# A change to a kernel

A Trainium2 kernel in Tile. Each change is traced through the code before it is run; then its result is given, and at the end why.

## The inputs

From the reference program:

~~~python
D_MODEL = 1024
BATCH = 1
SEQ = 256
DEPTH = 1
GLA_HEADS = 4
GLA_DK = D_MODEL // 2 // GLA_HEADS
GLA_DV = D_MODEL // GLA_HEADS
GLA_QK_W = GLA_HEADS * GLA_DK
GLA_V_W = GLA_HEADS * GLA_DV
GLA_GATE_RANK = 16
GLA_GATE_NORMALIZER = 16.0
GLA_LOG_GATE_MIN = -0.5
GLA_CHUNK = 64
SWA_HEADS = 8
SWA_KV_HEADS = 2
SWA_HEAD_DIM = 128
SWA_Q_W = SWA_HEADS * SWA_HEAD_DIM
SWA_KV_W = SWA_KV_HEADS * SWA_HEAD_DIM
SWA_WINDOW = 128
SWA_BLOCK = 128
ROPE_THETA = 10000.0
D_FF = -(-8 * D_MODEL // (3 * 256)) * 256
NORM_EPS = 1e-6
IN_SPLITS = (GLA_QK_W, GLA_QK_W, GLA_V_W, GLA_V_W, GLA_GATE_RANK, GLA_GATE_RANK,
             SWA_Q_W, SWA_KV_W, SWA_KV_W, D_MODEL, D_MODEL)
D_IN = sum(IN_SPLITS)
DEPTH_2 = 2
MLA_HEADS = 4
QK_NOPE = 128
QK_ROPE = 64
V_HEAD = 128
Q_RANK = 384
KV_RANK = 256
Q_BLOCK = 128
HG_HEADS = 4
HG_KEY = 128
HG_VAL = 128
HG_CHUNK = 64
MLA_WIDTH = MLA_HEADS * V_HEAD
HG_WIDTH = HG_HEADS * HG_VAL
HG_FDIM = HG_HEADS * HG_KEY
DENSE_FF = 2816
TOP_K = 2
def setup_inputs(seed=0):
    out = dict(first_inputs(seed))
    for name, value in second_inputs(seed + 1).items():
        if name != "x":
            out[name + "_2"] = value
    return out
def setup_inputs(seed=0):
    import zlib
    import numpy as np
    out = dict(_drawn_inputs(seed))
    spreads = {}
    factors = {'gla_gate_bias_fwd': 4.422,
     'gla_gate_bias_bwd': 2.817,
     'gla_out_norm_g': 3.125,
     'swa_q_norm_g': 3.329,
     'swa_k_norm_g': 4.454,
     'swa_sinks': 8.0,
     'q_a_norm_2': 5.192,
     'kv_a_norm_2': 4.609,
     'hg_lower_bounds_2': 8.0,
     'hg_out_norm_2': 4.821,
     'ffn_norm_2': 3.601}
    for name, (base, spread) in spreads.items():
        noise = np.random.default_rng([zlib.crc32(name.encode()), seed]).standard_normal(out[name].shape)
        drawn = base * np.exp(spread * noise) if base else spread * noise
        out[name] = __import__('jax').numpy.asarray(drawn.astype(out[name].dtype))
    for name, factor in factors.items():
        out[name] = (out[name] * factor).astype(out[name].dtype)
    return out
~~~

## The kernel

This version passes the check below. Parts that the changes do not touch are left out, as marked.

~~~python
import math
from contextlib import ExitStack
import numpy as np
import concourse.bass as bass
import concourse.tile as tile
from concourse import mybir
from concourse._compat import with_exitstack
F32 = mybir.dt.float32
F32R = mybir.dt.float32r
I32 = mybir.dt.int32
U32 = mybir.dt.uint32
AF = mybir.ActivationFunctionType
ALU = mybir.AluOpType
AX = mybir.AxisListType
PSUM = bass.MemoryType.PSUM
P = 128
T = 256
NT = 2
D = 1024
KD = D // P
D_FF = 2816
EXPERT_FF = 3584
NE = 8
EPS = 1e-6
NEG = -1e30
MAGIC = 12582912.0
AHEAD = 3
EARLY = 2
RAW_BUFS, RAW2_BUFS, HI_BUFS, T4_BUFS, OHT_BUFS = 6, 6, 4, 17, 2
def _layout(parts):
    off, table = 0, {}
    for name, width in parts:
        table[name] = (off, width)
        off += width
    return table, off
C0, C0W = _layout([("ident", 128), ("ones", 128)])
C1, C1W = _layout([("rot", 128), ("glam", 128), ("sw0", 256), ("sw1", 256), ("cos", 256), ("sin", 256)])
C2, C2W = _layout([("rot2", 128), ("dup", 128), ("duprot", 128), ("mla", 128), ("hgm", 1024), ("invf", 1),
                   ("sgn", 1)])
C3, C3W = _layout([("tri", 128), ("slots", 256), ("low", 64)])
def _constants():
    f = np.float32
# ... lines 43 to 46 left out
    def put(c, table, name, value):
        o, w = table[name]
        c[: value.shape[0], o:o + w] = value
# ... lines 50 to 61 left out
    put(c1, C1, "cos", np.tile(np.cos(ang), (2, 1)).astype(f))
# ... lines 63 to 80 left out
    put(c2, C2, "invf", np.tile(inv2, 4)[:, None])
    put(c2, C2, "sgn", np.where(i % 64 < 32, -1.0, 1.0).astype(f)[:, None])
    put(c3, C3, "tri", (i[:, None] < i[None, :]).astype(f))
    put(c3, C3, "slots", np.tile(np.arange(1, 257, dtype=f), (P, 1)))
    e = np.arange(NE)
    put(c3, C3, "low", np.tile((e[None, :] < e[:, None]).astype(f).reshape(1, -1), (P, 1)))
    return {"c0": c0, "c1": c1, "c2": c2, "c3": c3}
def _bcast(ap, n):
    return bass.AP(tensor=ap.tensor, offset=ap.offset, ap=[[0, P], [1, n]])
@with_exitstack
def tile_kernel(ctx: ExitStack, tc: tile.TileContext, a: dict, out: bass.AP, dbg=None, upto=99):
    nc = tc.nc
    dbg = dbg or {}
    def dump(name, ap):
        if name in dbg:
            nc.sync.dma_start(dbg[name], ap)
    top = ctx.enter_context(tc.tile_pool(name="top", bufs=1))
    rawp = ctx.enter_context(tc.tile_pool(name="rawp", bufs=RAW_BUFS))
    hip = ctx.enter_context(tc.tile_pool(name="hip", bufs=HI_BUFS))
    small = ctx.enter_context(tc.tile_pool(name="small", bufs=3))
    c0 = top.tile([P, C0W], F32, name="c0")
    nc.sync.dma_start(c0, a["c0"])
    ident = c0[:, 0:128]
    ones = c0[:, 128:256]
    mhalf = top.tile([P, 8], F32, name="mhalf")
    nc.gpsimd.memset(mhalf, -0.5)
    raw_pools = [(rawp, "raw")]
    raw_turn = [0]
    def load(src, k0, kt, c, n, pieces=None):
        pool, tag = raw_pools[raw_turn[0] % len(raw_pools)]
        raw_turn[0] += 1
        raw = pool.tile([P, 2048], F32, tag=tag, name="raw")
        rv = raw[:, :kt * n].rearrange("p (k n) -> p k n", n=n)
        o = 0
        for pc, pw in pieces or [(c, n)]:
            nc.sync.dma_start(rv[:, :, o:o + pw],
                              src[k0 * P:(k0 + kt) * P, pc:pc + pw].rearrange("(k p) n -> p k n", p=P))
            o += pw
        return raw
    def part_of(raw, k0, j, m, n):
        hi = hip.tile([P, 1024], F32R, tag="hi", name="hi")[:, :m * n]
        rj = raw[:, j * n:(j + m) * n]
        lo = hip.tile([P, 1024], F32R, tag="lo", name="lo")[:, :m * n]
        nc.scalar.copy(hi, rj)
        nc.vector.tensor_sub(lo, rj, hi.bitcast(F32))
        return k0 + j, m, hi.rearrange("p (k n) -> p k n", n=n), lo.rearrange("p (k n) -> p k n", n=n)
    def unit(src, k0, kt, c, n, pieces=None):
        raw = load(src, k0, kt, c, n, pieces)
        step = max(1, 1024 // n)
        return [part_of(raw, k0, j, min(step, kt - j), n) for j in range(0, kt, step)]
    def mm(o, w, v, start, stop):
        nc.tensor.matmul(o, w, v, start=start, stop=stop, skip_group_check=True)
    def feat(ps, x, src, c, widths, K, step=4, in_turn=False):
        xh, xl = x
        n = sum(widths)
        for u0 in range(0, K, step):
            for k0, m, hi, lo in unit(src, u0, min(step, K - u0), c, n):
                blocks, o = [], 0
                for f, w in enumerate(widths):
                    blocks.append((f, w, slice(o, o + w)))
                    o += w
                for group in [[b] for b in blocks] if in_turn else [blocks]:
                    for f, w, fs in group:
                        for k in range(k0, k0 + m):
                            mm(ps[:w, f, :], hi[:, k - k0, fs], xh[:, k, :], k == 0 and f % 2 == 0, False)
                            mm(ps[:w, f, :], hi[:, k - k0, fs], xl[:, k, :], False, False)
                    for f, w, fs in group:
                        for k in range(k0, k0 + m):
                            mm(ps[:w, f, :], lo[:, k - k0, fs], xh[:, k, :], False, k == K - 1)
    def tok_part(o, x, t, part, first, last, cs=slice(None)):
        xh, xl = x
        k0, m, hi, lo = part
        ts = slice(t * P, (t + 1) * P)
        for k in range(k0, k0 + m):
            nc.tensor.matmul(o, xh[:, k, ts], hi[:, k - k0, cs], start=first and k == k0, stop=False)
            nc.tensor.matmul(o, xl[:, k, ts], hi[:, k - k0, cs], start=False, stop=False)
        for k in range(k0, k0 + m):
            nc.tensor.matmul(o, xh[:, k, ts], lo[:, k - k0, cs], start=False, stop=last and k == k0 + m - 1)
    def tok(ps, x, src, c, n, K, step=4):
        for u0 in range(0, K, step):
            for part in unit(src, u0, min(step, K - u0), c, n):
                for t in range(NT):
                    tok_part(ps[:, t, :n], x, t, part, part[0] == 0, part[0] + part[1] == K)
    def rsqrt_of(v, n, y=None):
        if y is None:
            y = small.tile([P, 8], F32, tag="ry", name="ry")[:, :n]
        nc.gpsimd.tensor_tensor(y, v, mhalf[:, :n], op=ALU.pow)
        return y
    def rsqrt(ss, n, dim):
        v = small.tile([P, 8], F32, tag="rv", name="rv")[:, :n]
        nc.gpsimd.tensor_scalar(v, ss, 1.0 / dim, EPS, op0=ALU.mult, op1=ALU.add)
        return rsqrt_of(v, n)
    def split(pool_tiles, src, s=None):
        hi, lo = pool_tiles
        nc.scalar.copy(hi, src)
        nc.vector.tensor_sub(lo, src, hi.bitcast(F32))
    c3 = top.tile([P, C3W], F32, name="c3")
    wr = top.tile([P, KD, NE], F32, name="wr")
    lg = top.tile([P, NT, NE], F32, name="lg")
    grows = top.tile([48, P], F32, name="grows")
    nc.sync.dma_start(grows[0:8, :], a["norm_mix_g"].rearrange("o (k p) -> (o k) p", p=P))
    x = top.tile([P, NT, D], F32, name="x")
    x_in = a["x"].rearrange("b (t p) d -> p (b t) d", p=P)
    for h in range(2):
        for t in range(NT):
            hs = slice(h * 512, (h + 1) * 512)
            nc.sync.dma_start(x[:, t, hs], x_in[:, t, hs])
    nc.sync.dma_start(grows[8:16, :], a["norm_ffn_g"].rearrange("o (k p) -> (o k) p", p=P))
    nc.sync.dma_start(grows[16:32, :], a["mix_norm_2"].rearrange("l (k p) -> (l k) p", p=P))
    nc.sync.dma_start(grows[32:48, :], a["ffn_norm_2"].rearrange("l (k p) -> (l k) p", p=P))
    xtp = ctx.enter_context(tc.tile_pool(name="xtp", bufs=1))
    xT = xtp.tile([P, KD, T], F32, tag="xT", name="xT")
    gcol = top.tile([P, 48], F32, name="gcol")
    out_v = out.rearrange("b (t p) d -> p (b t) d", p=P)
    with ExitStack() as dense:
        t4p = dense.enter_context(tc.tile_pool(name="t4p", bufs=T4_BUFS))
        wkp = dense.enter_context(tc.tile_pool(name="wkp", bufs=4))
        acc = dense.enter_context(tc.tile_pool(name="acc", bufs=2, space=PSUM))
        pap = dense.enter_context(tc.tile_pool(name="pap", bufs=4, space=PSUM))
        def t4(name, dt=F32):
            return t4p.tile([P, 1024], dt, tag="t4", name=name)
        def pa():
            return pap.tile([P, 512], F32, tag="pa", name="pa")
        def accum():
            return acc.tile([P, 1024], F32, tag="acc", name="accum")
        def feat_acc():
            return accum().rearrange("p (f t) -> p f t", t=T)
        def tok_acc():
            return accum().rearrange("p (t n) -> p t n", t=NT)
        class HL:
            def __init__(self, parts):
                self.parts = parts
            def __getitem__(self, key):
                p, k, s = key
                return self.parts[k // 4][p, k % 4, s]
        class Norm:
            def __init__(self, n):
                self.g = 8 * n
                self.hi = [t4("nh", F32R).rearrange("p (k t) -> p k t", t=T) for _ in range(2)]
                self.lo = [t4("nl", F32R).rearrange("p (k t) -> p k t", t=T) for _ in range(2)]
                self.part = wkp.tile([P, 2, T], F32, tag="nsq", name="nsq", bufs=1)
                self.rt = small.tile([P, NT], F32, tag="nrt", name="nrt")
                self.rb = wkp.tile([P, T], F32, tag="nrb", name="nrb", bufs=2)
                self.xT = HL(self.hi), HL(self.lo)
            def block(self, k):
                g = gcol[:, self.g + k:self.g + k + 1]
                hi, lo = self.hi[k // 4][:, k % 4, :], self.lo[k // 4][:, k % 4, :]
                nc.scalar.activation(hi, xT[:, k, :], AF.Copy, scale=g)
                nc.vector.scalar_tensor_tensor(lo, xT[:, k, :], g, hi.bitcast(F32), op0=ALU.mult, op1=ALU.subtract)
            def squares(self, j):
                sq = t4("sq").rearrange("p (k t) -> p k t", t=T)
                nc.scalar.activation(sq, xT[:, 4 * j:4 * j + 4, :], AF.Square, scale=1.0 / 32.0)
                nc.vector.reduce_sum(self.part[:, j, :], sq.rearrange("p k t -> p t k"), axis=AX.X)
            def finish(self):
                ps = pa()
                for t in range(NT):
                    for j in range(2):
                        nc.tensor.matmul(ps[:, t:t + 1], self.part[:, j, t * P:(t + 1) * P], ones[:, 0:1],
                                         start=j == 0, stop=j == 1)
                v = small.tile([P, NT], F32, tag="nv", name="nv")
                nc.vector.tensor_scalar(v, ps[:, 0:NT], EPS, None, op0=ALU.add)
                rsqrt_of(v, NT, self.rt)
                bcast_free(self.rb, self.rt)
            def rbb(self, n):
                return self.rb[:, None, :].to_broadcast([P, n, T])
        def bcast_free(dst, cols_):
            diag = wkp.tile([P, NT, P], F32, tag="w2", name="diag")
            prb = pa()
            for t in range(NT):
                nc.vector.tensor_scalar(diag[:, t, :], ident, cols_[:, t:t + 1], None, op0=ALU.mult)
            nc.tensor.matmul(prb[:, :T], ones, diag.rearrange("p t q -> p (t q)"), start=True, stop=True)
            nc.scalar.copy(dst, prb[:, :T])
        def residual(ps, j, nt):
            for i in range(2):
                k = 4 * j + 2 * i
                nc.vector.tensor_add(xT[:, k:k + 2, :], xT[:, k:k + 2, :], ps[:, 2 * i:2 * i + 2, :])
                nt.block(k)
                nt.block(k + 1)
            nt.squares(j)
        def ffn(nt, w_gate, w_up, cg, cu, w_down, nxt):
            po = [pa().rearrange("p (f t) -> p f t", t=T) for _ in range(4)]
            blocks = [(f, min(512, D_FF - f)) for f in range(0, D_FF, 512)]
            pend = None
            def down(b):
                f0, w, hh, hl = b
                for u0 in range(0, w // P, 2):
                    k0 = f0 // P + u0
                    parts = unit(w_down, k0, 2, 0, D)
                    end = k0 + 2 == D_FF // P
                    order = [(p, f) for f in range(KD) for p in parts] if end else \
                        [(p, f) for p in parts for f in range(KD)]
                    for (k, _, hi, lo), f in order:
                        o, fs, kk = po[f // 2][:, f % 2, :], slice(f * P, (f + 1) * P), k - f0 // P
                        mm(o, hi[:, 0, fs], hh[:, kk, :], k == 0 and f % 2 == 0, False)
                        mm(o, hi[:, 0, fs], hl[:, kk, :], False, False)
                        mm(o, lo[:, 0, fs], hh[:, kk, :], False, k + 1 == D_FF // P)
                        if k + 1 == D_FF // P and f % 2:
                            nc.vector.tensor_add(xT[:, f - 1:f + 1, :], xT[:, f - 1:f + 1, :], po[f // 2])
                            nxt.block(f - 1)
                            nxt.block(f)
                            if f % 4 == 3:
                                nxt.squares(f // 4)
            for f0, w in blocks:
                nf = w // P
                step = 4 if nf == 4 else 8
                pg = feat_acc()
                feat(pg, nt.xT, w_gate, cg + f0, [P] * nf, KD, step)
                sg = t4("sg").rearrange("p (f t) -> p f t", t=T)[:, :nf, :]
                nc.vector.tensor_tensor(sg, pg[:, :nf, :], nt.rbb(nf), op=ALU.mult)
                nc.scalar.activation(sg, sg, AF.Silu)
                hd = t4("hd").rearrange("p (f t) -> p f t", t=T)[:, :nf, :]
                nc.gpsimd.tensor_tensor(hd, sg, nt.rbb(nf), op=ALU.mult)
                pu = feat_acc()
                feat(pu, nt.xT, w_up, cu + f0, [P] * nf, KD, step)
                nc.vector.tensor_mul(hd, hd, pu[:, :nf, :])
                hh = t4("hh", F32R).rearrange("p (f t) -> p f t", t=T)
                hl = t4("hl", F32R).rearrange("p (f t) -> p f t", t=T)
                split((hh[:, :nf, :], hl[:, :nf, :]), hd)
                if pend is not None:
                    down(pend)
                pend = (f0, w, hh, hl)
            down(pend)
            nxt.finish()
        with ExitStack() as b1:
            b1p = b1.enter_context(tc.tile_pool(name="b1p", bufs=1))
            c1 = b1p.tile([P, C1W], F32, name="c1")
            nc.sync.dma_start(c1, a["c1"])
            def k1(name):
                o, w = C1[name]
                return c1[:, o:o + w]
# ... lines 311 to 326 left out
            rt2 = b1p.tile([P, NT], F32, name="rt2")
            nc.vector.tensor_mul(rt2, rt_, rt_)
            rts = b1p.tile([P, NT], F32, name="rts")
# ... lines 330 to 333 left out
            rows = b1p.tile([16, P], F32, name="rows")
# ... lines 335 to 343 left out
            cols = b1p.tile([P, 12], F32, name="cols")
            nc.vector.tensor_copy(cols, pr[:, :12])
            sinkb = b1p.tile([P, 8], F32, name="sinkb")
            nc.sync.dma_start(sinkb, _bcast(a["swa_sinks"], 8))
            nsink = b1p.tile([P, 8], F32, name="nsink")
            nc.vector.tensor_scalar(nsink, sinkb, -1.0, None, op0=ALU.mult)
            ggb = b1p.tile([P, 256], F32, name="ggb")
# ... lines 351 to 364 left out
            lr = b1p.tile([32, T], F32, name="lr")
# ... lines 366 to 390 left out
            for d in range(2):
# ... lines 392 to 396 left out
                fac = small.tile([P, 4], F32, tag="fac", name="fac")
# ... lines 398 to 414 left out
                ko = wkp.tile([P, 4, P], F32, tag="w2", name="koff")
# ... lines 416 to 420 left out
            A = [t4("gA"), t4("gA")]
# ... lines 422 to 452 left out
            for t in range(NT):
                sso = small.tile([P, 4], F32, tag="sso", name="sso")
                ogt = t4("og")
                pos = []
                for hp in range(2):
                    po = pa().rearrange("p (h d) -> p h d", d=256)
                    for j in range(2):
# ... lines 460 to 463 left out
                        junk = wkp.tile([P, 512], F32, tag="w2", name="junk2")
# ... lines 465 to 479 left out
            sk = wkp.tile([P, NT, 256], F32, tag="w2", name="sk")
            sv = b1p.tile([P, NT, 256], F32, name="sv")
# ... lines 482 to 484 left out
            ssk = small.tile([P, 4], F32, tag="ssk", name="ssk")
            junk = wkp.tile([P, 512], F32, tag="w2", name="junk")
# ... lines 487 to 491 left out
            kT = b1p.tile([P, 2, T], F32, name="skT")
# ... lines 493 to 497 left out
            def rope(z, nh, n):
                for h in range(0, nh, 2):
                    pr = pa().rearrange("p (g t) -> p g t", t=T)
                    nc.tensor.matmul(pr, k1("rot"), z[:, h:h + 2, :], start=True, stop=True)
                    tmp = wkp.tile([P, 2, T], F32, tag="w2", name="ropet")
                    nc.vector.tensor_tensor(tmp, pr, rt[:, 2 * n + 1:2 * n + 2, :].to_broadcast([P, 2, T]),
                                            op=ALU.mult)
                    nc.vector.tensor_tensor(z[:, h:h + 2, :], z[:, h:h + 2, :],
                                            rt[:, 2 * n:2 * n + 1, :].to_broadcast([P, 2, T]), op=ALU.mult)
                    nc.vector.tensor_add(z[:, h:h + 2, :], z[:, h:h + 2, :], tmp)
# ... lines 508 to 510 left out
            for g in range(2):
# ... lines 512 to 523 left out
                ssq = small.tile([P, NT, 4], F32, tag="ssq", name="ssq")
# ... lines 525 to 527 left out
                qs = small.tile([P, NT, 4], F32, tag="sqs", name="sqs")
                nc.gpsimd.tensor_tensor(qs, rq.rearrange("p (t h) -> p t h", t=NT),
                                        rts[:, :, None].to_broadcast([P, NT, 4]), op=ALU.mult)
                nqs = small.tile([P, NT, 4], F32, tag="nqs", name="nqs")
                nc.gpsimd.tensor_scalar(nqs, qs, -1.0, None, op0=ALU.mult)
                sinkg = sinkb[:, 4 * g:4 * g + 4]
                for t in range(NT):
# ... lines 535 to 542 left out
                    mx = small.tile([P, 4], F32, tag="mx", name="mx")
                    nc.vector.reduce_max(mx, pm, axis=AX.X)
                    nm = small.tile([P, 4], F32, tag="nm", name="nm")
                    nc.gpsimd.tensor_mul(nm, mx, nqs[:, t, :])
                    nc.vector.tensor_tensor(nm, nm, nsink[:, 4 * g:4 * g + 4], op=ALU.min)
                    rs = small.tile([P, 4], F32, tag="rs", name="rs")
# ... lines 549 to 551 left out
                    es = small.tile([P, 4], F32, tag="es", name="es")
# ... lines 553 to 557 left out
                    PT = t4("PT").rearrange("p (b h q) -> p b h q", b=2, h=4)
# ... lines 559 to 571 left out
            def hl4(parts):
                return HL([z.rearrange("p (k t) -> p k t", t=T) for z in parts])
            dump("swa", soh[0].bitcast(F32))
            dump("gla", goh[0].bitcast(F32))
            def gated(base, j, src, w):
                pg = feat_acc()
                feat(pg, hT, w_in, base + 512 * j, [P] * 4, KD)
                gt = t4("gate")
                gv = gt.rearrange("p (f t) -> p f t", t=T)
                nc.vector.tensor_tensor(gv, pg, nt.rbb(4), op=ALU.mult)
                nc.scalar.activation(gt, gt, AF.Sigmoid)
                py = feat_acc()
                feat(py, src, w, 512 * j, [P] * 4, KD)
                nc.vector.tensor_mul(gv, gv, py)
                return gt
# ... lines 587 to 602 left out
        nt, nxt = nxt, Norm(2)
        ffn(nt, a["w_ffn_in"][0], a["w_ffn_in"][0], 0, D_FF, a["w_ffn_out"][0], nxt)
        dump("x1", xT)
        b2p = dense.enter_context(tc.tile_pool(name="b2p", bufs=1))
# ... lines 607 to 609 left out
        c2 = b2p.tile([P, C2W], F32, name="c2")
        nc.sync.dma_start(c2, a["c2"])
        def k2(name):
            o, w = C2[name]
            return c2[:, o:o + w]
        hgm = k2("hgm").rearrange("p (m t) -> p m t", t=P)
        posi = wkp.tile([P, T], I32, tag="w2", name="posi")
        nc.sync.dma_start(posi, _bcast(a["positions_2"], T))
        ang = wkp.tile([P, T], F32, tag="w2", name="ang")
        nc.vector.tensor_copy(ang, posi)
        nc.vector.tensor_scalar(ang, ang, k2("invf"), None, op0=ALU.mult)
        trig = b2p.tile([P, 2, T], F32, name="trig")
# ... lines 622 to 625 left out
        for n in range(2):
            red = trig[:, n, :]
            kt = wkp.tile([P, T], F32, tag="w2", name="kturn")
# ... lines 629 to 639 left out
        rows = b2p.tile([18, P], F32, name="rows2")
# ... lines 641 to 645 left out
        cols = b2p.tile([P, 18], F32, name="cols2")
        nc.vector.tensor_copy(cols, pr[:, :18])
        lbm = b2p.tile([P, 2, 2, 4], F32, name="lbm")
        lbe = b2p.tile([P, 3, 4], F32, name="lbe")
# ... lines 650 to 662 left out
        hgb = b2p.tile([P, 2, P], F32, name="hgb")
        for l in range(2):
            nc.sync.dma_start(hgb[:, l, :], _bcast(a["hg_out_norm_2"][l:l + 1], P))
        smask = b2p.tile([P, 16, 64], F32, name="smask")
# ... lines 667 to 669 left out
        def hsplit(hi, lo, src, ncols_k, gcol):
            for k in range(ncols_k):
                g = cols[:, gcol + k:gcol + k + 1]
                nc.scalar.activation(hi[:, k, :], src[:, k, :], AF.Copy, scale=g)
                nc.vector.scalar_tensor_tensor(lo[:, k, :], src[:, k, :], g, hi[:, k, :].bitcast(F32),
                                               op0=ALU.mult, op1=ALU.subtract)
        def layer_mix(l, nt, nxt):
# ... lines 677 to 706 left out
            A = t4("hA")
# ... lines 708 to 734 left out
            def level(n):
                h = 1 << n
                X = t4("hX")
# ... lines 738 to 767 left out
            kpe0 = wkp.tile([64, T], F32, tag="w2", name="kpe0")
# ... lines 769 to 778 left out
            ssc = small.tile([P, 2, NT], F32, tag="ssc", name="ssc")
# ... lines 780 to 785 left out
            rcq = small.tile([P, 2, NT], F32, tag="rcq", name="rcq")
# ... lines 787 to 789 left out
            rkb = wkp.tile([P, T], F32, tag="rkb", name="rkb", bufs=1)
# ... lines 791 to 794 left out
            pet = wkp.tile([P, NT, T], F32, tag="w2", name="pet")
            nc.vector.tensor_tensor(pet, ppe, trig, op=ALU.mult)
            kpe = wkp.tile([P, 2, T], F32, tag="kpe", name="kpe", bufs=1)
# ... lines 798 to 804 left out
            qp = wkp.tile([P, 2, T], F32, tag="qp", name="qp", bufs=1)
# ... lines 806 to 822 left out
            tq = wkp.tile([P, 2, T], F32, tag="w2", name="tq")
# ... lines 824 to 852 left out
            for t in (1, 0):
                nk = (t + 1) * P
                ts = slice(t * P, (t + 1) * P)
                S = t4("mS").rearrange("p (h k) -> p h k", k=T)
# ... lines 857 to 867 left out
                mx = small.tile([P, 4], F32, tag="mmx", name="mmx")
                nc.vector.reduce_max(mx, S[:, :, :nk], axis=AX.X)
                nc.gpsimd.tensor_scalar(mx, mx, qs[:, t:t + 1], -1.0, op0=ALU.mult, op1=ALU.mult)
                rs = small.tile([P, 4], F32, tag="mrs", name="mrs")
# ... lines 872 to 877 left out
                PT = t4("mPT").rearrange("p (b h q) -> p b h q", b=2, h=4)
# ... lines 879 to 900 left out
            fac = small.tile([P, 2, 4, 2], F32, tag="hfac", name="hfac")
# ... lines 902 to 906 left out
            for n, src in ((0, ke), (1, qe)):
                o = wkp.tile([P, 4, P], F32, tag="w2", name="hoff")
# ... lines 909 to 916 left out
            Ao = wkp.tile([P, 4, P], F32, tag="w2", name="Ao")
# ... lines 918 to 930 left out
            for t in range(NT):
                ts = slice(t * P, (t + 1) * P)
                po = pa().rearrange("p (h d) -> p h d", d=P)
                for h in range(4):
                    hs = slice(h * P, (h + 1) * P)
                    if t:
                        nc.tensor.matmul(po[:, h, :], Ao[:, h, :], iv[:, 0, hs], start=True, stop=False)
                    nc.tensor.matmul(po[:, h, :], Av[:, t, h, :], iv[:, t, hs], start=t == 0, stop=True)
                sso = small.tile([P, 4], F32, tag="hss", name="hss")
                junk = wkp.tile([P, 512], F32, tag="w2", name="junk3")
                for h in range(4):
                    nc.scalar.activation(junk[:, :P], po[:, h, :], AF.Square, accum_out=sso[:, h:h + 1])
                ro = rsqrt(sso, 4, P)
                og = wkp.tile([P, 4, P], F32, tag="w2", name="hog")
                for h in range(4):
                    nc.vector.scalar_tensor_tensor(og[:, h, :], po[:, h, :], ro[:, h:h + 1],
                                                   rg[:, t, h * P:(h + 1) * P], op0=ALU.mult, op1=ALU.mult)
                pt = pa().rearrange("p (k t) -> p k t", t=P)
                for k in range(4):
                    nc.tensor.transpose(pt[:, k, :], og[:, k, :], ident)
                split((oh[1][:, :, ts], ol[1][:, :, ts]), pt)
            dump("mla%d" % l, oh[0].rearrange("p k t -> p (k t)").bitcast(F32))
            dump("hg%d" % l, oh[1].rearrange("p k t -> p (k t)").bitcast(F32))
            plg = pa() if nxt is None else None
            for j in range(2):
                px = feat_acc()
                feat(px, (HL(oh), HL(ol)), a["w_out_2"][l], 512 * j, [P] * 4, KD, in_turn=True)
                if nxt is not None:
                    residual(px, j, nxt)
                    continue
                for i in range(4):
                    k = 4 * j + i
                    nc.vector.tensor_add(xT[:, k, :], xT[:, k, :], px[:, i, :])
                    for t in range(NT):
                        nc.tensor.matmul(plg[:, t * NE:(t + 1) * NE], xT[:, k, t * P:(t + 1) * P], wr[:, k, :],
                                         start=k == 0 and t == 0, stop=k == KD - 1, skip_group_check=True)
            if nxt is None:
                nc.vector.tensor_copy(lg.rearrange("p t e -> p (t e)"), plg[:, :NT * NE])
        nt, nxt = nxt, Norm(4)
        layer_mix(0, nt, nxt)
        nxt.finish()
        dump("xa0", xT)
        nt, nxt = nxt, Norm(3)
        ffn(nt, a["dense_w_gate_2"][0], a["dense_w_up_2"][0], 0, 0, a["dense_w_down_2"][0], nxt)
        dump("xb0", xT)
        layer_mix(1, nxt, None)
        dump("xa1", x)
    with ExitStack() as moe:
        mp = moe.enter_context(tc.tile_pool(name="mp", bufs=1, reuse_waits="tile"))
        m2 = moe.enter_context(tc.tile_pool(name="m2", bufs=2, reuse_waits="tile"))
        raw2 = moe.enter_context(tc.tile_pool(name="raw2", bufs=RAW2_BUFS, reuse_waits="tile"))
        gup = moe.enter_context(tc.tile_pool(name="gup", bufs=4, space=PSUM, reuse_waits="tile"))
        tpp = moe.enter_context(tc.tile_pool(name="tpp", bufs=2, space=PSUM, reuse_waits="tile"))
        dnp = moe.enter_context(tc.tile_pool(name="dnp", bufs=1, space=PSUM, reuse_waits="tile"))
        raw_pools[:] = [(rawp, "raw")] * RAW_BUFS + [(raw2, "raw2")] * RAW2_BUFS + [(xtp, "xT")]
        raw_turn[0] = 0
        slots = c3[:, 128:384]
        low = c3[:, 384:448].rearrange("p (e f) -> p e f", f=NE)
        def bank(pool, tag):
            return pool.tile([P, 512], F32, tag=tag, name=tag)
        hh = mp.tile([P, NT, D], F32R, name="hh")
        hl = mp.tile([P, NT, D], F32R, name="hl")
        def tiny(name, dt=F32):
            return mp.tile([P, NT, NE], dt, name=name)
        def bc(z):
            return z[:, :, None].to_broadcast([P, NT, NE])
        def dispatch(base, pos_of, gate_of, n):
            oh = m2.tile([P, NT, n, P], F32R, tag="oh", name="oh", bufs=1)
            for t in range(NT):
                for j in range(n):
                    nc.vector.tensor_scalar(oh[:, t, j, :], slots[:, base:base + P], pos_of(t, j), None,
                                            op0=ALU.is_equal)
            yield None
            xs = [m2.tile([P, KD, n * P], F32R, tag="xs%d" % i, name="xs", bufs=1) for i in range(2)]
            ohT = m2.tile([P, n, T], F32R, tag="ohT", name="ohT", bufs=OHT_BUFS)
            gs = m2.tile([P, n, 2], F32, tag="gs", name="gs")
            yield xs, ohT, gs
            for k in range(0, KD, 2):
                px = bank(tpp, "tp").rearrange("p (k n) -> p k n", k=2)
                for kk in range(2):
                    for i, (src, t) in enumerate([(z, t) for z in (hh, hl) for t in range(NT)]):
                        nc.tensor.matmul(px[:, kk, :n * P], src[:, t, (k + kk) * P:(k + kk + 1) * P],
                                         oh[:, t].rearrange("p n s -> p (n s)"), start=i == 0, stop=i == 3)
# ... lines 1014 to 1035 left out
            def __init__(self):
                self.halves = []
                self.split = 0
                self.due = {}
                self.now = 0
            def add(self, src, k0, kt, c, n, take, after=None):
                box, step = [], max(1, 1024 // n)
                for j in range(0, kt, step):
                    last = j + step >= kt
                    self.halves.append((box, (src, k0, kt, c, n), j, step, take, after if last else None))
            def later(self, n, f):
                self.due.setdefault(self.now + n, []).append(f)
            def ahead(self, n):
                while self.split < min(n, len(self.halves)):
                    box, spec, j, m, _, _ = self.halves[self.split]
                    if not box:
                        box.append(load(*spec))
                    box.append(part_of(box[0], spec[1], j, m, spec[4]))
                    self.split += 1
            def run(self):
                while self.now < len(self.halves) or self.due:
                    i = self.now
                    self.ahead(i + 1 + AHEAD)
                    if i < len(self.halves):
                        box, spec, j, m, take, after = self.halves[i]
                        take(box[1 + j // m])
                        if after is not None:
                            after()
                    for f in self.due.pop(i, ()):
                        f()
                    self.now += 1
        def expert(steps, xs, ss, ohT, gs, wg, wu, wd, hold=None):
# ... lines 1068 to 1070 left out
                def take(part):
                    xh, xl = xs()
                    k0, m, hi, lo = part
                    if k0 == 0:
                        st[key] = bank(gup, "gu")
                    for k in range(k0, k0 + m):
                        nc.tensor.matmul(st[key], xh[:, k, ss], hi[:, k - k0, :], start=k == 0, stop=False)
                        nc.tensor.matmul(st[key], xl[:, k, ss], hi[:, k - k0, :], start=False, stop=False)
                    for k in range(k0, k0 + m):
                        nc.tensor.matmul(st[key], xh[:, k, ss], lo[:, k - k0, :], start=False, stop=k == KD - 1)
                for u0 in range(0, KD, 4):
                    steps.add(w, u0, 4, b * 512, 512, take, after if u0 + 4 == KD else None)
            def silu():
                sg = st["sg"] = m2.tile([P, 512], F32, tag="sg", name="sg", bufs=1)
                nc.scalar.activation(sg, st["g"], AF.Silu, scale=gs()[:, 1:2])
            def hidden(b):
                def f():
                    hd = m2.tile([P, 512], F32, tag="hd", name="hd", bufs=1)
                    nc.vector.scalar_tensor_tensor(hd, st["u"], gs()[:, 1:2], st["sg"], op0=ALU.mult, op1=ALU.mult)
                    steps.later(3, lambda: turned(b, hd))
                return f
            def turned(b, hd):
                pt = bank(tpp, "tp")
                for k in range(4):
                    nc.tensor.transpose(pt[:, k * P:(k + 1) * P], hd[:, k * P:(k + 1) * P], ident)
                th = m2.tile([P, 512], F32R, tag="th", name="th")
                tl = m2.tile([P, 512], F32R, tag="tl", name="tl")
                split((th, tl), pt)
                st[b] = th, tl
            def down(b):
                def take(part):
                    k, _, hi, lo = part
                    if k == 0:
                        st["d"] = dnp.tile([P, D], F32, tag="dn", name="pd")
# ... lines 1105 to 1116 left out
            def gated():
                half(0)
            def half(h):
                hs = slice(h * 512, (h + 1) * 512)
                yh = m2.tile([P, 512], F32R, tag="sg", name="yh", bufs=1)
                yl = m2.tile([P, 512], F32R, tag="hd", name="yl", bufs=1)
                nc.scalar.activation(yh, st["d"][:, hs], AF.Copy, scale=gs()[:, 0:1])
                nc.vector.scalar_tensor_tensor(yl, st["d"][:, hs], gs()[:, 0:1], yh.bitcast(F32),
                                               op0=ALU.mult, op1=ALU.subtract)
                steps.later(2, lambda: combined(h, yh, yl))
            def combined(h, yh, yl):
                hs = slice(h * 512, (h + 1) * 512)
                for t in range(NT):
                    pc = bank(tpp, "tp")
                    o = ohT()[:, t * P:(t + 1) * P]
                    nc.tensor.matmul(pc, o, yh, start=True, stop=False)
                    nc.tensor.matmul(pc, o, yl, start=False, stop=True)
                    nc.vector.tensor_add(x[:, t, hs], x[:, t, hs], pc)
                if h == 0:
                    half(1)
# ... lines 1137 to 1145 left out
        def pair(e0):
            return dispatch(0, lambda t, j: pos[:, t, e0 + j:e0 + j + 1], lambda t, j: gr[:, t, e0 + j, :], 2)
        def dispatched(gen, box, steps):
            def go():
                got = next(gen, False)
                if got is not False:
                    if got is not None:
                        box.append(got)
                    steps.later(1, go)
            return go
        def experts():
            hold = None
            for e in range(NE):
                box, j = boxes[e // 2], e % 2
                hold = expert(steps, lambda box=box: box[0][0], slice(j * P, (j + 1) * P),
                              lambda box=box, j=j: box[0][1][:, j, :], lambda box=box, j=j: box[0][2][:, j, :],
                              wg[e], wu[e], wd[e], hold)
                if j == 1 and e + 1 < NE:
                    hold()
                    hold = None
                    steps.due.setdefault(len(steps.halves) - 9, []).append(
                        dispatched(pair(e + 1), boxes[e // 2 + 1], steps))
            hold()
        boxes = [[] for _ in range(NE // 2)]
        ranks = mp.tile([P, 2, P], F32R, name="ranks")
        nc.vector.tensor_copy(ranks[:, 0, :], c3[:, 0:128])
        nc.vector.tensor_copy(ranks[:, 1, :], ones)
        steps = Steps()
        experts()
        steps.ahead(EARLY)
        place = tiny("place")
        over = mp.tile([P, NE, NE], F32, name="over")
        same = mp.tile([P, NE, NE], F32, name="same")
        for t in range(NT):
            mine = lg[:, t, :, None].to_broadcast([P, NE, NE])
            other = lg[:, t:t + 1, :].to_broadcast([P, NE, NE])
            nc.vector.tensor_tensor(same, other, mine, op=ALU.is_equal)
            nc.vector.tensor_tensor(over, other, mine, op=ALU.is_gt)
            nc.vector.tensor_tensor(same, same, low, op=ALU.mult)
            nc.vector.tensor_add(over, over, same)
            nc.vector.reduce_sum(place[:, t, :], over, axis=AX.X)
        sel = tiny("sel", F32R)
        nc.vector.tensor_scalar(sel, place, 2.0, None, op0=ALU.is_lt)
        one = [tiny("one0"), tiny("one1")]
        ppos = bank(tpp, "tp")
        for t in range(NT):
            o = ppos[:, t * NE:(t + 1) * NE]
            for s in range(t):
                nc.tensor.matmul(o, ranks[:, 1, :], sel[:, s, :], start=s == 0, stop=False)
            nc.tensor.matmul(o, ranks[:, 0, :], sel[:, t, :], start=t == 0, stop=True)
        for s in range(NT):
            nc.tensor.matmul(ppos[:, 16:24], ranks[:, 1, :], sel[:, s, :], start=s == 0, stop=s == 1)
        pos = tiny("pos")
        nc.vector.scalar_tensor_tensor(pos.rearrange("p t e -> p (t e)"), ppos[:, :16], 1.0,
                                       sel.rearrange("p t e -> p (t e)").bitcast(F32), op0=ALU.add, op1=ALU.mult)
        fss = mp.tile([P, 2, NT], F32, name="fss")
        def squares():
            for j in range(2):
                js = slice(j * 512, (j + 1) * 512)
                for t in range(NT):
                    junk = m2.tile([P, 512], F32, tag="sg", name="junk", bufs=1)
                    nc.scalar.activation(junk, x[:, t, js], AF.Square, scale=1.0 / 32.0,
                                         accum_out=fss[:, j, t:t + 1])
        for k in range(0, KD, 2):
            pt = bank(tpp, "tp").rearrange("p (t d) -> p t d", t=NT)
            ks = slice(k * P, (k + 2) * P)
            for t in range(NT):
                for i in range(2):
                    nc.tensor.transpose(pt[:, t, i * P:(i + 1) * P], xT[:, k + i, t * P:(t + 1) * P], ident)
            nc.scalar.copy(hh[:, :, ks], pt)
            nc.scalar.copy(x[:, :, ks], pt)
            nc.gpsimd.tensor_sub(hl[:, :, ks], x[:, :, ks], hh[:, :, ks].bitcast(F32))
        squares()
        rr = mp.tile([P, NT], F32, name="rr")
        nc.gpsimd.tensor_add(rr, fss[:, 0, :], fss[:, 1, :])
        nc.gpsimd.tensor_scalar(rr, rr, EPS, None, op0=ALU.add)
        rsqrt_of(rr, NT, rr)
        cnt = mp.tile([P, 1], F32, name="cnt")
        nc.vector.reduce_max(cnt, ppos[:, 16:24], axis=AX.X)
        cnti = mp.tile([P, 1], I32, name="cnti")
        nc.vector.tensor_copy(cnti, cnt)
        for n in range(2):
            nc.vector.tensor_scalar(one[n], place, float(n), None, op0=ALU.is_equal)
        mm = mp.tile([P, 2, NT], F32, name="mm")
        gp = mp.tile([P, 2, NT], F32, name="gp")
        nc.vector.reduce_max(mm[:, 0, :], lg, axis=AX.X)
        nc.vector.scalar_tensor_tensor(place, one[0], -3e38, lg, op0=ALU.mult, op1=ALU.add)
        nc.vector.reduce_max(mm[:, 1, :], place, axis=AX.X)
        nc.vector.tensor_sub(gp[:, 1, :], mm[:, 1, :], mm[:, 0, :])
        nc.vector.tensor_mul(gp[:, 1, :], gp[:, 1, :], rr)
# ... lines 1236 to 1239 left out
        gr = mp.tile([P, NT, NE, 2], F32, name="gr")
# ... lines 1241 to 1245 left out
        with tc.manual_schedule(engines={mybir.EngineType.PE, mybir.EngineType.DVE, mybir.EngineType.Activation}):
            start = pair(0)
            for _ in range(3):
                got = next(start)
                if got is not None:
                    boxes[0].append(got)
            steps.due[0] = [dispatched(start, None, steps)]
            steps.run()
        raw_pools[:] = [z for z in raw_pools if z[0] is not xtp]
        fg = xtp.tile([P, KD, T], F32, tag="xT", name="fg")
        fg = fg.rearrange("p k n -> p (k n)")[:, :D]
        nc.sync.dma_start(fg, _bcast(a["final_norm_2"], D))
        squares()
        top_count = nc.values_load(cnti[0:1, 0:1], min_val=0, max_val=T)
        with tc.If(top_count > P):
            with tc.For_i(0, NE, 1) as e:
                pe = mp.tile([P, NT], F32, name="pe")
                nc.vector.tensor_copy(pe[:, :, None], pos[:, :, bass.ds(e, 1)])
                ge = mp.tile([P, NT, 2], F32, name="ge")
                nc.vector.tensor_copy(ge[:, :, None, :], gr[:, :, bass.ds(e, 1), :])
                rest = dispatch(P, lambda t, j: pe[:, t:t + 1], lambda t, j: ge[:, t, :], 1)
                xs, ohT, gs = [got for got in rest if got is not None][0]
                we = [w[bass.ds(e, 1)].rearrange("o k n -> (o k) n") for w in (wg, wu, wd)]
                steps = Steps()
                expert(steps, lambda: xs, slice(0, P), lambda: ohT[:, 0, :], lambda: gs[:, 0, :], *we)()
                steps.run()
            squares()
        hn = m2.tile([P, KD, 2 * P], F32, tag="xs1", name="hn", bufs=1).rearrange("p k n -> p (k n)")
        h = [hn[:, t * D:(t + 1) * D] for t in range(NT)]
        v = small.tile([P, NT], F32, tag="fv", name="fv")
        nc.vector.scalar_tensor_tensor(v, fss[:, 0, :], EPS, fss[:, 1, :], op0=ALU.add, op1=ALU.add)
        r = rsqrt_of(v, NT)
        for t in range(NT):
            nc.vector.scalar_tensor_tensor(h[t], x[:, t, :], r[:, t:t + 1], fg, op0=ALU.mult, op1=ALU.mult)
            nc.sync.dma_start(out_v[:, t, :], h[t])
_INS = ['x', 'norm_mix_g', 'w_in', 'gla_gate_up_fwd', 'gla_gate_bias_fwd', 'gla_gate_up_bwd', 'gla_gate_bias_bwd',
# ... lines 1282 to 1286 left out
_OUTS = [((1, 256, 1024), 'float32')]
def kernel(**inputs):
# ... lines 1289 to 1295 left out
    def add(name, a):
        arrays[f"in_{name}_dram"] = a
        args[name] = nc.dram_tensor(f"in_{name}_dram", a.shape, _mybir.dt.from_np(a.dtype),
                                    kind="ExternalInput").ap()
# ... lines 1300 to 1304 left out
    for i, (shape, dtype) in enumerate(_OUTS):
        dt = _mybir.dt.from_np(_np.dtype(dtype))
        outs.append(nc.dram_tensor(f"out_{i}_dram", shape, dt, kind="ExternalOutput").ap())
# ... lines 1308 to 1313 left out
~~~

## The check

Each version is built for the chip and then run in the instruction-level simulator with its race detector on. The run must end, and the outputs must be finite and agree with the reference within bounds. A version can fail by a data race, a semaphore race, a deadlock, NaN or inf, wrong values, a read of memory that it has not written, or a refusal by the build. The simulator fills memory that was never written with NaN and refuses most reads of bytes that still belong to an earlier tile. Tile gives a tile its slot at its first write; tiles of one tag take their slots in the order in which the code first writes them, while other ready work may be reordered; a deadlock over slots is found when the kernel is built.

## Change 1, to the kernel above

~~~diff
--- before.py
+++ after.py
@@ -26,7 +26,7 @@
 MAGIC = 12582912.0
 AHEAD = 3
 EARLY = 2
-RAW_BUFS, RAW2_BUFS, HI_BUFS, T4_BUFS, OHT_BUFS = 6, 6, 4, 17, 2
+RAW_BUFS, RAW2_BUFS, HI_BUFS, T4_BUFS, OHT_BUFS = 4, 8, 4, 17, 2
 def _layout(parts):
     off, table = 0, {}
     for name, width in parts:
@@ -96,6 +96,7 @@
             nc.sync.dma_start(dbg[name], ap)
     top = ctx.enter_context(tc.tile_pool(name="top", bufs=1))
     rawp = ctx.enter_context(tc.tile_pool(name="rawp", bufs=RAW_BUFS))
+    rawq = ctx.enter_context(tc.tile_pool(name="rawq", bufs=2))
     hip = ctx.enter_context(tc.tile_pool(name="hip", bufs=HI_BUFS))
     small = ctx.enter_context(tc.tile_pool(name="small", bufs=3))
     c0 = top.tile([P, C0W], F32, name="c0")
@@ -104,7 +105,7 @@
     ones = c0[:, 128:256]
     mhalf = top.tile([P, 8], F32, name="mhalf")
     nc.gpsimd.memset(mhalf, -0.5)
-    raw_pools = [(rawp, "raw")]
+    raw_pools = [(rawp, "raw")] * RAW_BUFS + [(rawq, "rawq")] * 2
     raw_turn = [0]
     def load(src, k0, kt, c, n, pieces=None):
         pool, tag = raw_pools[raw_turn[0] % len(raw_pools)]
@@ -191,6 +192,12 @@
     xtp = ctx.enter_context(tc.tile_pool(name="xtp", bufs=1))
     xT = xtp.tile([P, KD, T], F32, tag="xT", name="xT")
     gcol = top.tile([P, 48], F32, name="gcol")
+    fss = top.tile([P, 2, NT], F32, name="fss")
+    sqj = top.tile([P, 512], F32, name="sqj")
+    def squares(j):
+        js = slice(j * 512, (j + 1) * 512)
+        for t in range(NT):
+            nc.scalar.activation(sqj, x[:, t, js], AF.Square, scale=1.0 / 32.0, accum_out=fss[:, j, t:t + 1])
     out_v = out.rearrange("b (t p) d -> p (b t) d", p=P)
     with ExitStack() as dense:
         t4p = dense.enter_context(tc.tile_pool(name="t4p", bufs=T4_BUFS))
@@ -951,7 +958,10 @@
                 split((oh[1][:, :, ts], ol[1][:, :, ts]), pt)
             dump("mla%d" % l, oh[0].rearrange("p k t -> p (k t)").bitcast(F32))
             dump("hg%d" % l, oh[1].rearrange("p k t -> p (k t)").bitcast(F32))
-            plg = pa() if nxt is None else None
+            if nxt is None:
+                raw_pools[:] = [(rawp, "raw")]
+                plg = pa()
+                hh, hl = (rawq.tile([P, NT, D], F32R, tag="rawq", name=n) for n in ("hh", "hl"))
             for j in range(2):
                 px = feat_acc()
                 feat(px, (HL(oh), HL(ol)), a["w_out_2"][l], 512 * j, [P] * 4, KD, in_turn=True)
@@ -964,8 +974,21 @@
                     for t in range(NT):
                         nc.tensor.matmul(plg[:, t * NE:(t + 1) * NE], xT[:, k, t * P:(t + 1) * P], wr[:, k, :],
                                          start=k == 0 and t == 0, stop=k == KD - 1, skip_group_check=True)
-            if nxt is None:
-                nc.vector.tensor_copy(lg.rearrange("p t e -> p (t e)"), plg[:, :NT * NE])
+                    if k + 1 == KD:
+                        nc.vector.tensor_copy(lg.rearrange("p t e -> p (t e)"), plg[:, :NT * NE])
+                    if k % 2:
+                        pt = pa().rearrange("p (t d) -> p t d", t=NT)
+                        ks = slice((k - 1) * P, (k + 1) * P)
+                        for t in range(NT):
+                            for b in range(2):
+                                nc.tensor.transpose(pt[:, t, b * P:(b + 1) * P], xT[:, k - 1 + b, t * P:(t + 1) * P],
+                                                    ident)
+                        nc.scalar.copy(x[:, :, ks], pt)
+                        nc.scalar.copy(hh[:, :, ks], pt)
+                        nc.gpsimd.tensor_sub(hl[:, :, ks], x[:, :, ks], hh[:, :, ks].bitcast(F32))
+                if j == 0:
+                    squares(0)
+            return (hh, hl) if nxt is None else None
         nt, nxt = nxt, Norm(4)
         layer_mix(0, nt, nxt)
         nxt.finish()
@@ -973,7 +996,7 @@
         nt, nxt = nxt, Norm(3)
         ffn(nt, a["dense_w_gate_2"][0], a["dense_w_up_2"][0], 0, 0, a["dense_w_down_2"][0], nxt)
         dump("xb0", xT)
-        layer_mix(1, nxt, None)
+        hh, hl = layer_mix(1, nxt, None)
         dump("xa1", x)
     with ExitStack() as moe:
         mp = moe.enter_context(tc.tile_pool(name="mp", bufs=1, reuse_waits="tile"))
@@ -988,8 +1011,6 @@
         low = c3[:, 384:448].rearrange("p (e f) -> p e f", f=NE)
         def bank(pool, tag):
             return pool.tile([P, 512], F32, tag=tag, name=tag)
-        hh = mp.tile([P, NT, D], F32R, name="hh")
-        hl = mp.tile([P, NT, D], F32R, name="hl")
         def tiny(name, dt=F32):
             return mp.tile([P, NT, NE], dt, name=name)
         def bc(z):
@@ -1174,16 +1195,15 @@
         experts()
         steps.ahead(EARLY)
         place = tiny("place")
-        over = mp.tile([P, NE, NE], F32, name="over")
-        same = mp.tile([P, NE, NE], F32, name="same")
-        for t in range(NT):
-            mine = lg[:, t, :, None].to_broadcast([P, NE, NE])
-            other = lg[:, t:t + 1, :].to_broadcast([P, NE, NE])
-            nc.vector.tensor_tensor(same, other, mine, op=ALU.is_equal)
-            nc.vector.tensor_tensor(over, other, mine, op=ALU.is_gt)
-            nc.vector.tensor_tensor(same, same, low, op=ALU.mult)
-            nc.vector.tensor_add(over, over, same)
-            nc.vector.reduce_sum(place[:, t, :], over, axis=AX.X)
+        over = mp.tile([P, NT, NE, NE], F32, name="over")
+        same = mp.tile([P, NT, NE, NE], F32, name="same")
+        mine = lg[:, :, :, None].to_broadcast([P, NT, NE, NE])
+        other = lg[:, :, None, :].to_broadcast([P, NT, NE, NE])
+        nc.vector.tensor_tensor(same, other, mine, op=ALU.is_equal)
+        nc.vector.tensor_tensor(over, other, mine, op=ALU.is_gt)
+        nc.vector.tensor_tensor(same, same, low[:, None].to_broadcast([P, NT, NE, NE]), op=ALU.mult)
+        nc.vector.tensor_add(over, over, same)
+        nc.vector.reduce_sum(place, over, axis=AX.X)
         sel = tiny("sel", F32R)
         nc.vector.tensor_scalar(sel, place, 2.0, None, op0=ALU.is_lt)
         one = [tiny("one0"), tiny("one1")]
@@ -1193,33 +1213,16 @@
             for s in range(t):
                 nc.tensor.matmul(o, ranks[:, 1, :], sel[:, s, :], start=s == 0, stop=False)
             nc.tensor.matmul(o, ranks[:, 0, :], sel[:, t, :], start=t == 0, stop=True)
-        for s in range(NT):
-            nc.tensor.matmul(ppos[:, 16:24], ranks[:, 1, :], sel[:, s, :], start=s == 0, stop=s == 1)
         pos = tiny("pos")
         nc.vector.scalar_tensor_tensor(pos.rearrange("p t e -> p (t e)"), ppos[:, :16], 1.0,
                                        sel.rearrange("p t e -> p (t e)").bitcast(F32), op0=ALU.add, op1=ALU.mult)
-        fss = mp.tile([P, 2, NT], F32, name="fss")
-        def squares():
-            for j in range(2):
-                js = slice(j * 512, (j + 1) * 512)
-                for t in range(NT):
-                    junk = m2.tile([P, 512], F32, tag="sg", name="junk", bufs=1)
-                    nc.scalar.activation(junk, x[:, t, js], AF.Square, scale=1.0 / 32.0,
-                                         accum_out=fss[:, j, t:t + 1])
-        for k in range(0, KD, 2):
-            pt = bank(tpp, "tp").rearrange("p (t d) -> p t d", t=NT)
-            ks = slice(k * P, (k + 2) * P)
-            for t in range(NT):
-                for i in range(2):
-                    nc.tensor.transpose(pt[:, t, i * P:(i + 1) * P], xT[:, k + i, t * P:(t + 1) * P], ident)
-            nc.scalar.copy(hh[:, :, ks], pt)
-            nc.scalar.copy(x[:, :, ks], pt)
-            nc.gpsimd.tensor_sub(hl[:, :, ks], x[:, :, ks], hh[:, :, ks].bitcast(F32))
-        squares()
+        squares(1)
         rr = mp.tile([P, NT], F32, name="rr")
         nc.gpsimd.tensor_add(rr, fss[:, 0, :], fss[:, 1, :])
         nc.gpsimd.tensor_scalar(rr, rr, EPS, None, op0=ALU.add)
         rsqrt_of(rr, NT, rr)
+        for s in range(NT):
+            nc.tensor.matmul(ppos[:, 16:24], ranks[:, 1, :], sel[:, s, :], start=s == 0, stop=s == 1)
         cnt = mp.tile([P, 1], F32, name="cnt")
         nc.vector.reduce_max(cnt, ppos[:, 16:24], axis=AX.X)
         cnti = mp.tile([P, 1], I32, name="cnti")
@@ -1255,7 +1258,8 @@
         fg = xtp.tile([P, KD, T], F32, tag="xT", name="fg")
         fg = fg.rearrange("p k n -> p (k n)")[:, :D]
         nc.sync.dma_start(fg, _bcast(a["final_norm_2"], D))
-        squares()
+        for j in range(2):
+            squares(j)
         top_count = nc.values_load(cnti[0:1, 0:1], min_val=0, max_val=T)
         with tc.If(top_count > P):
             with tc.For_i(0, NE, 1) as e:
@@ -1269,7 +1273,8 @@
                 steps = Steps()
                 expert(steps, lambda: xs, slice(0, P), lambda: ohT[:, 0, :], lambda: gs[:, 0, :], *we)()
                 steps.run()
-            squares()
+            for j in range(2):
+                squares(j)
         hn = m2.tile([P, KD, 2 * P], F32, tag="xs1", name="hn", bufs=1).rearrange("p k n -> p (k n)")
         h = [hn[:, t * D:(t + 1) * D] for t in range(NT)]
         v = small.tile([P, NT], F32, tag="fv", name="fv")
~~~

### Trace

1. The diff, in order.
- Constants: `RAW_BUFS` 6 to 4, `RAW2_BUFS` 6 to 8.
- New pool `rawq`, 2 slots; dense loads rotate over four `raw` and two `rawq`.
- New `top` tiles `fss`, `sqj`, and an outer `squares(j)`.
- `layer_mix`, when `nxt is None`: loads go to `rawp` only, and `hh`, `hl` are taken from `rawq`.
- In its `k` loop: the `lg` copy moves in, transposes go through `pa()`, and copies go to `x`, `hh`, `hl`. `squares(0)` follows `j == 0`, and the pair is returned.
- MoE: `hh`, `hl` leave `mp`. `over`, `same` become [P, 2, 8, 8].
- The count matmuls move after `rr`, the old transpose loop goes, and `squares(1)` stays.
- Later calls become loops over `squares(j)`.

2. Slots of `rawq`. A raw tile is 2048 x 4 = 8192 B; `hh` and `hl` are 2 x 1024 x 4 = 8192 B each. Loads 0 to 3 use `raw`, 4 and 5 use `rawq`, and load 6 wraps to `raw`. Could a later load queue behind `hh` in `rawq` for ever? `raw_pools[:] = [(rawp, "raw")]` runs before the first `feat` of the tail, and the MoE list names `rawp`, `raw2` and `xtp` only. No tile follows `hl` in that tag. `hh` and `hl` wait for earlier raws, whose readers are `part_of` copies ahead in the code. `rawq` was entered on `ctx`, so both tiles outlive the `dense` stack.

3. Dense loads during the tail. Four `raw` slots serve `feat` at K = 8: two loads per `j`, four in all. Each is released by its own two splits, none of which needs a later load, so narrower rotation costs only prefetch.

4. PSUM in the tail. `acc` is 2 x 2 banks and `pap` is 4 banks, 8 as before. `plg` holds one `pa` slot from k = 0 to k = 7. `pt` tiles come at k = 1, 3, 5, 7 and each frees after two ACT copies, so three slots serve four tiles. Is `plg` freed? At k = 7 the copy to `lg` stands after both `t` matmuls, and its sixteen columns are complete. The transposes clear bits only in their own bank, not in that of `plg`.

5. Transpose indices. k = 1: `ks` is 0:256, with `xT` blocks 0 and 1 landing at `pt[:, t, 0:128]` and `[128:256]`. k = 3: 256:512. k = 7: 768:1024. Each block was updated by `tensor_add(xT[:, k, :]...)` in this or the preceding trip. All 1024 columns of `x`, `hh`, `hl` are written for both `t`. The [P, 2, 256] view has the shape of the destination slices.

6. Does overwriting `x` in dense lose live data? The printed dense code works on `xT` after the start; `x` is reached only by its load and by left-out lines. `layer_mix` is partly left out, so a local rebinding of `x` cannot be excluded, but no printed line has one. The loop names `b` and `t` are not needed afterwards under old values.

7. Engines. PSUM is read by ACT. GpSimd's `tensor_sub(hl, x, hh)` has only SBUF operands, as the Trainium skill's PSUM page demands for that engine. Its inputs come from the two ACT copies just before it; cross-engine waits come from tile tracking. `hl` is produced as F32R, the type the dispatch matmul reads.

8. `squares(0)` after j = 0 reads columns 0:512, written at k = 1 and 3. `squares(1)` reads 512:1024, written at k = 5 and 7. `fss` therefore has all four columns before `rr` adds them. The single `sqj` is write-only scratch on ACT and is tracked as an ordinary tile. The later recomputations rewrite `fss` after `rr` has read it, and `v` reads the final values.

9. Ranking. `over` is [2, 8, 8] per partition: `mine` has steps (8, 1, 0), `other` (8, 0, 1), `low` (0, 8, 1). Is that too many dimensions? The Trainium skill's page on DVE scalar operands describes the tensor-tensor form as three 3-D patterns. Its SBUF page takes partitions from dim 0 and carries the count separately, so three free dims fit. `reduce_sum` over the last axis yields [P, 2, 8], the shape of `place`. Element (t, e, f) compares `lg[t, f]` with `lg[t, e]`, the same comparison as the old body for each t.

10. Count matmuls. `ppos` columns 0:16 are accumulated and read into `pos`; columns 16:24 then start with `start=s == 0`. By the skill's PSUM page that clears bits over the bank, not data, and no group in 0:16 is open any longer. `cnt` reads after them. Removing the transpose loop leaves `ppos` in one of two `tp` slots, with less pressure than before.

11. `xT` as load buffer. The MoE list is 4 + 8 + 1 = 13 entries, equal to the old 6 + 6 + 1. Entry 12 takes `xtp`'s only slot; its write waits for the dense transposes and logit matmuls, all earlier in code. `steps.ahead(EARLY)` needs one load, entry 0. After `xtp` is removed, twelve entries remain in both versions.

12. MoE space, with 32 B padding. `top`: 1024 + 32 + 1792 + 256 + 64 + 512 + 8192 + 192 + 32 + 2048 = 14144. `rawp` 32768, `rawq` 16384, `hip` 32768, `xtp` 8192, `raw2` 65536: running 169792. `m2`: 2048 + 16384 + 4096 + 64 + 2048 + 2048 + 8192 = 34880, giving 204672. Printed `mp` tiles about 2720 and `small` about 2112: 209504 against about 212,800. It fits with roughly 3.3 KB spare, less any tile in left-out lines.

13. Dense space. The raw buffers keep 49152 B in total, and growth is 2080 B from `fss` and `sqj`. `top`, raws, `hip`, `xT`, `small`, seventeen `t4` slots and `wkp` come to about 193408, and the printed `b2p` tiles add 14080, giving 207488. `b1p` may have tiles in left-out lines, so its total cannot be formed with certainty from the print; no printed line exceeds the limit.

14. The `If` body. `dispatch` in the loop reads `hh` and `hl`, which nothing overwrites since `rawq` leaves the rotation. `squares` there uses `sqj`, allocated outside the loop, and does not compete for tag `sg`.

15. Weighing. No printed line gives a race, an unwritten read or a slot cycle. The riskiest new access is `hh`/`hl` in the raw slots, closed by the `raw_pools[:]` assignment ahead of them. The remaining doubt is the unformed `b1p` total. The forecast is a pass.

Verdict before the run: it passes the check (chance of passing: 82 in 100).

### Result

The version passed the check.

## Why change 1 passed

A near version deadlocked:

~~~text
DeadlockException: Deadlock detected!
Tile raw_10461 (needed by I-10462, InstDMACopy from kernel.py::117) is waiting for a slot of tag 'xT' of pool 'xtp' (bufs=1); all of that tag's slots are held by raw_10145.
Tile raw_10486 (needed by I-10487, InstDMACopy from kernel.py::117) is waiting for a slot of tag 'raw' (without tag= or offset=, a tile's tag is its name) of pool 'rawp' (bufs=4); all of that tag's slots are held by raw_10167, raw_10192, raw_10214, raw_10238.
If the tiles on a line above must be live at the same time, raise bufs= for their tag or give some of them another tag.
  line 1313, in kernel: with _tile.TileContext(nc) as tc:
~~~

From that version to this one:

~~~diff
--- before.py
+++ after.py
@@ -194,9 +194,9 @@
     gcol = top.tile([P, 48], F32, name="gcol")
     fss = top.tile([P, 2, NT], F32, name="fss")
-    junk = top.tile([P, 512], F32, name="junk0")
+    sqj = top.tile([P, 512], F32, name="sqj")
     def squares(j):
         js = slice(j * 512, (j + 1) * 512)
         for t in range(NT):
-            nc.scalar.activation(junk, x[:, t, js], AF.Square, scale=1.0 / 32.0, accum_out=fss[:, j, t:t + 1])
+            nc.scalar.activation(sqj, x[:, t, js], AF.Square, scale=1.0 / 32.0, accum_out=fss[:, j, t:t + 1])
     out_v = out.rearrange("b (t p) d -> p (b t) d", p=P)
     with ExitStack() as dense:
~~~

The scratch of `squares(j)` could most easily break. Python looks up a closure's name when it is called. `tile_kernel` itself later runs `junk = wkp.tile([P, 512], F32, tag="w2", name="junk")`, and the `junk2` tile is bound to the same name; both stand in its `with` and `for` blocks, not in a nested function. In the near version `squares` writes `junk`, so by its first call the name means a dense `w2` tile, not the `top` tile. The unique name `sqj` keeps the binding on `top`; no printed line rebinds it.

The rename is the only difference, so the rebinding is the cause. It makes the old `w2` tile live until the last `squares`, after `steps.run()`. Tile's release depends on all accessors. The message names only loads stuck behind `xT` and `raw` slots. Likely the MoE tiles that reuse the closed dense pools' space wait for that tile, while its last writes stand behind the MoE work, so raw tiles are never freed; the message does not name that pair.

The kernel before the change made `junk` inside its own `squares`, from `m2`, so no outer binding mattered. The deciding rule is Python scoping in the code, with Tile's release rule. The near version gives no program.

On a chip. No chip run of this version is shown, and a pass in the simulator leaves that open.

The trace in hindsight. No step reached the deciding point: step 8 calls `sqj` "tracked as an ordinary tile" and step 14 places it outside the loop, but neither asks which binding `squares` sees when called. Step 6 asked the rebinding question for `x`, `b` and `t` only. Step 6 is also false in "`x` is reached only by its load and by left-out lines": the printed dense block also has `dump("xa1", x)`. Steps 2, 3 and 11 do close the raw-slot risks. The sums recount: 14144, 34880, 209504 (about 3,300 B spare) and 207488. Steps 6, 12 and 13 leaned on left-out lines; the pass settles the `b1p` space doubt and that of unseen tiles for the build.

To carry over. When a change moves a helper to an outer function and lets it capture a tile by name, search the rest of that function for later assignments to the same name, including those inside `with` and `for` blocks, before the helper's last call.
